# Deferred emission of the per-token sum-of-squares on ScalarE at the end of the first FFN, and ordering of the memory preparation behind the output-weight splits

A Trainium2 kernel in Tile, reviewed for correctness before it was run.

## The reference

~~~python
import math
import jax, jax.numpy as jnp
from jax import lax
import numpy as np
D_MODEL = 1024
BATCH = 1
SEQ = 512
DEPTH = 1
MEM_LEN = 256
EPS = 1e-6
SSD_HEADS = 16
SSD_HEAD_DIM = 64
SSD_WIDTH = SSD_HEADS * SSD_HEAD_DIM
SSD_GROUPS = 4
SSD_STATE = 128
CONV_WIDTH = 4
SSD_CHUNK = 128
CONV_CH = SSD_WIDTH + 2 * SSD_GROUPS * SSD_STATE
DA_HEADS = 8
DA_HEAD_DIM = 64
DA_V_DIM = 2 * DA_HEAD_DIM
DA_WIDTH = DA_HEADS * DA_V_DIM
Q_BLOCK = 128
NUM_BUCKETS = 32
MAX_DISTANCE = 128
IN_SIZES = (SSD_WIDTH, CONV_CH, SSD_HEADS, DA_WIDTH, DA_WIDTH, DA_WIDTH)
IN_WIDTH = SSD_WIDTH + CONV_CH + SSD_HEADS + 3 * DA_WIDTH
MIX_WIDTH = SSD_WIDTH + DA_WIDTH
CROSS_HEADS = 4
CROSS_HEAD_DIM = D_MODEL // CROSS_HEADS
D_FF = 2816
kernel_name = 'hymba_ssd_diffattn_macaron_layer'
def rms_norm(x, w):
    x32 = x.astype(jnp.float32)
    y = x32 * lax.rsqrt(jnp.mean(x32 * x32, axis=-1, keepdims=True) + EPS)
    return y.astype(x.dtype) * w
def swiglu(h, w_in, w_out):
    gate, up = jnp.split(h @ w_in, 2, axis=-1)
    return (jax.nn.silu(gate) * up) @ w_out
def split_sizes(u, sizes):
    idx, acc = [], 0
    for s in sizes[:-1]:
        acc += s
        idx.append(acc)
    return jnp.split(u, idx, axis=-1)
def causal_dwconv(u, w, b):
    y = lax.conv_general_dilated(u, w[:, None, :], window_strides=(1,),
                                 padding=[(CONV_WIDTH - 1, 0)],
                                 dimension_numbers=('NWC', 'WIO', 'NWC'),
                                 feature_group_count=u.shape[-1])
    return y + b
def ssd_scan(xh, dt, a, b_in, c_in):
    bsz, seqlen, nh, hp = xh.shape
    ng, ns = b_in.shape[2], b_in.shape[3]
    r = nh // ng
    nc = seqlen // SSD_CHUNK
    xdt = (xh * dt[..., None]).reshape(bsz, nc, SSD_CHUNK, ng, r, hp)
    la = (dt * a).reshape(bsz, nc, SSD_CHUNK, ng, r)
    bc = b_in.reshape(bsz, nc, SSD_CHUNK, ng, ns)
    cc = c_in.reshape(bsz, nc, SSD_CHUNK, ng, ns)
    la_cum = jnp.cumsum(la, axis=2)
    causal = jnp.tril(jnp.ones((SSD_CHUNK, SSD_CHUNK), dtype=bool))
    seg = la_cum[:, :, :, None] - la_cum[:, :, None, :]
    decay = jnp.exp(jnp.where(causal[None, None, :, :, None, None], seg, -jnp.inf))
    cb = jnp.einsum('bclgn,bcsgn->bclsg', cc, bc)
    y_diag = jnp.einsum('bclsg,bclsgr,bcsgrp->bclgrp', cb, decay, xdt)
    decay_to_end = jnp.exp(la_cum[:, :, -1:] - la_cum)
    chunk_states = jnp.einsum('bclgn,bclgr,bclgrp->bcgrpn', bc, decay_to_end, xdt)
    chunk_decay = jnp.exp(la_cum[:, :, -1])
    def step(state, inp):
        st, dec = inp
        return state * dec[..., None, None] + st, state
    init = jnp.zeros_like(chunk_states[:, 0])
    _, prev = lax.scan(step, init, (jnp.moveaxis(chunk_states, 1, 0),
                                    jnp.moveaxis(chunk_decay, 1, 0)))
    prev = jnp.moveaxis(prev, 0, 1)
    y_off = jnp.einsum('bclgn,bcgrpn,bclgr->bclgrp', cc, prev, jnp.exp(la_cum))
    return (y_diag + y_off).reshape(bsz, seqlen, nh, hp)
def rel_bucket(rel):
    n = jnp.maximum(-rel, 0)
    max_exact = NUM_BUCKETS // 2
    nf = jnp.maximum(n, 1).astype(jnp.float32)
    large = max_exact + (jnp.log(nf / max_exact) / math.log(MAX_DISTANCE / max_exact)
                         * (NUM_BUCKETS - max_exact)).astype(jnp.int32)
    large = jnp.minimum(large, NUM_BUCKETS - 1)
    return jnp.where(n < max_exact, n, large)
def diff_attention(q, k, v, lam, rel_bias):
    bsz, seqlen, nh, _, dh = q.shape
    nb = seqlen // Q_BLOCK
    scale = dh ** -0.5
    qb = jnp.moveaxis(q.reshape(bsz, nb, Q_BLOCK, nh, 2, dh), 1, 0)
    k_pos = jnp.arange(seqlen)
    def block(args):
        q_blk, i = args
        q_pos = i * Q_BLOCK + jnp.arange(Q_BLOCK)
        rel = k_pos[None, :] - q_pos[:, None]
        bias = jnp.transpose(rel_bias[rel_bucket(rel)], (2, 0, 1)).astype(jnp.float32)
        logits = jnp.einsum('bqhcd,bkhcd->bhcqk', q_blk, k,
                            preferred_element_type=jnp.float32) * scale
        logits = logits + bias[None, :, None]
        logits = jnp.where(rel[None, None, None] <= 0, logits, -jnp.inf)
        p = jax.nn.softmax(logits, axis=-1)
        w = p[:, :, 0] - lam * p[:, :, 1]
        return jnp.einsum('bhqk,bkhe->bqhe', w.astype(v.dtype), v,
                          preferred_element_type=jnp.float32)
    out = lax.map(block, (qb, jnp.arange(nb)))
    return jnp.moveaxis(out, 0, 1).reshape(bsz, seqlen, nh, 2 * dh)
def hybrid_mixer(h, w_in, conv_w, conv_b, dt_bias, a_log, d_skip, ssd_norm_w,
                 lq1, lk1, lq2, lk2, subln_w, rel_bias, w_out, lambda_init):
    bsz, seqlen, _ = h.shape
    z, xbc, dt_raw, q, k, v = split_sizes(h @ w_in, IN_SIZES)
    xbc = jax.nn.silu(causal_dwconv(xbc, conv_w, conv_b))
    xs, bs, cs = jnp.split(xbc, [SSD_WIDTH, SSD_WIDTH + SSD_GROUPS * SSD_STATE], axis=-1)
    dt = jax.nn.softplus(dt_raw.astype(jnp.float32) + dt_bias.astype(jnp.float32))
    a = -jnp.exp(a_log.astype(jnp.float32))
    xh = xs.reshape(bsz, seqlen, SSD_HEADS, SSD_HEAD_DIM).astype(jnp.float32)
    y = ssd_scan(xh, dt, a,
                 bs.reshape(bsz, seqlen, SSD_GROUPS, SSD_STATE).astype(jnp.float32),
                 cs.reshape(bsz, seqlen, SSD_GROUPS, SSD_STATE).astype(jnp.float32))
    y = y + d_skip.astype(jnp.float32)[:, None] * xh
    y = y.reshape(bsz, seqlen, SSD_WIDTH) * jax.nn.silu(z.astype(jnp.float32))
    yg = y.reshape(bsz, seqlen, SSD_GROUPS, SSD_WIDTH // SSD_GROUPS)
    yg = yg * lax.rsqrt(jnp.mean(yg * yg, axis=-1, keepdims=True) + EPS)
    y_ssd = yg.reshape(bsz, seqlen, SSD_WIDTH).astype(h.dtype) * ssd_norm_w
    q = q.reshape(bsz, seqlen, DA_HEADS, 2, DA_HEAD_DIM)
    k = k.reshape(bsz, seqlen, DA_HEADS, 2, DA_HEAD_DIM)
    v = v.reshape(bsz, seqlen, DA_HEADS, DA_V_DIM)
    lam = (jnp.exp(jnp.sum(lq1.astype(jnp.float32) * lk1.astype(jnp.float32)))
           - jnp.exp(jnp.sum(lq2.astype(jnp.float32) * lk2.astype(jnp.float32)))
           + lambda_init)
    o = diff_attention(q, k, v, lam, rel_bias)
    o = o * lax.rsqrt(jnp.mean(o * o, axis=-1, keepdims=True) + EPS)
    y_attn = (o.astype(h.dtype) * subln_w * (1.0 - lambda_init)).reshape(bsz, seqlen, DA_WIDTH)
    return jnp.concatenate([y_ssd, y_attn], axis=-1) @ w_out
def memory_cross_attention(h, mem_n, w_cq, w_ck, w_cv, w_co):
    bsz, seqlen, _ = h.shape
    mlen = mem_n.shape[1]
    q = (h @ w_cq).reshape(bsz, seqlen, CROSS_HEADS, CROSS_HEAD_DIM)
    k = (mem_n @ w_ck).reshape(bsz, mlen, CROSS_HEADS, CROSS_HEAD_DIM)
    v = (mem_n @ w_cv).reshape(bsz, mlen, CROSS_HEADS, CROSS_HEAD_DIM)
    logits = jnp.einsum('bqhd,bkhd->bhqk', q, k,
                        preferred_element_type=jnp.float32) * (CROSS_HEAD_DIM ** -0.5)
    p = jax.nn.softmax(logits, axis=-1)
    o = jnp.einsum('bhqk,bkhd->bqhd', p.astype(v.dtype), v).reshape(bsz, seqlen, D_MODEL)
    return o @ w_co
def setup_inputs(seed: int = 0) -> dict:
    key = jax.random.key(seed)
    ks = jax.random.split(key, 32)
    f32 = jnp.float32
    def nrm(k, shape, scale):
        return jax.random.normal(k, shape, f32) * scale
    def gain(k, shape):
        return 1.0 + 0.02 * jax.random.normal(k, shape, f32)
    L = DEPTH
    dt0 = jnp.exp(jax.random.uniform(ks[10], (L, SSD_HEADS), f32,
                                     math.log(1e-3), math.log(1e-1)))
    dt_bias = dt0 + jnp.log(-jnp.expm1(-dt0))
    a_log = jnp.log(jax.random.uniform(ks[11], (L, SSD_HEADS), f32, 1.0, 16.0))
    return {
        'x': jax.random.normal(ks[0], (BATCH, SEQ, D_MODEL), f32),
        'mem': jax.random.normal(ks[1], (BATCH, MEM_LEN, D_MODEL), f32),
        'norm_ffn1_w': gain(ks[2], (L, D_MODEL)),
        'ffn1_w_in': nrm(ks[3], (L, D_MODEL, 2 * D_FF), D_MODEL ** -0.5),
        'ffn1_w_out': nrm(ks[4], (L, D_FF, D_MODEL), D_FF ** -0.5),
        'norm_mix_w': gain(ks[5], (L, D_MODEL)),
        'w_in_mix': nrm(ks[6], (L, D_MODEL, IN_WIDTH), D_MODEL ** -0.5),
        'conv_w': nrm(ks[7], (L, CONV_WIDTH, CONV_CH), CONV_WIDTH ** -0.5),
        'conv_b': nrm(ks[8], (L, CONV_CH), 0.01),
        'dt_bias': dt_bias,
        'a_log': a_log,
        'd_skip': gain(ks[9], (L, SSD_HEADS)),
        'ssd_norm_w': gain(ks[12], (L, SSD_WIDTH)),
        'lambda_q1': nrm(ks[13], (L, DA_HEAD_DIM), 0.1),
        'lambda_k1': nrm(ks[14], (L, DA_HEAD_DIM), 0.1),
        'lambda_q2': nrm(ks[15], (L, DA_HEAD_DIM), 0.1),
        'lambda_k2': nrm(ks[16], (L, DA_HEAD_DIM), 0.1),
        'subln_w': gain(ks[17], (L, DA_V_DIM)),
        'rel_bias': nrm(ks[18], (NUM_BUCKETS, DA_HEADS), 0.2),
        'w_out_mix': nrm(ks[19], (L, MIX_WIDTH, D_MODEL), MIX_WIDTH ** -0.5),
        'norm_cross_w': gain(ks[20], (L, D_MODEL)),
        'norm_mem_w': gain(ks[21], (L, D_MODEL)),
        'w_cq': nrm(ks[22], (L, D_MODEL, D_MODEL), D_MODEL ** -0.5),
        'w_ck': nrm(ks[23], (L, D_MODEL, D_MODEL), D_MODEL ** -0.5),
        'w_cv': nrm(ks[24], (L, D_MODEL, D_MODEL), D_MODEL ** -0.5),
        'w_co': nrm(ks[25], (L, D_MODEL, D_MODEL), D_MODEL ** -0.5),
        'norm_ffn2_w': gain(ks[26], (L, D_MODEL)),
        'ffn2_w_in': nrm(ks[27], (L, D_MODEL, 2 * D_FF), D_MODEL ** -0.5),
        'ffn2_w_out': nrm(ks[28], (L, D_FF, D_MODEL), D_FF ** -0.5),
        'norm_final_w': gain(ks[29], (D_MODEL,)),
    }
def reference(x, mem, norm_ffn1_w, ffn1_w_in, ffn1_w_out, norm_mix_w, w_in_mix,
              conv_w, conv_b, dt_bias, a_log, d_skip, ssd_norm_w,
              lambda_q1, lambda_k1, lambda_q2, lambda_k2, subln_w, rel_bias,
              w_out_mix, norm_cross_w, norm_mem_w, w_cq, w_ck, w_cv, w_co,
              norm_ffn2_w, ffn2_w_in, ffn2_w_out, norm_final_w):
    for l in range(DEPTH):
        lambda_init = 0.8 - 0.6 * math.exp(-0.3 * l)
        x = x + 0.5 * swiglu(rms_norm(x, norm_ffn1_w[l]), ffn1_w_in[l], ffn1_w_out[l])
        x = x + hybrid_mixer(rms_norm(x, norm_mix_w[l]), w_in_mix[l], conv_w[l], conv_b[l],
                             dt_bias[l], a_log[l], d_skip[l], ssd_norm_w[l],
                             lambda_q1[l], lambda_k1[l], lambda_q2[l], lambda_k2[l],
                             subln_w[l], rel_bias, w_out_mix[l], lambda_init)
        x = x + memory_cross_attention(rms_norm(x, norm_cross_w[l]),
                                       rms_norm(mem, norm_mem_w[l]),
                                       w_cq[l], w_ck[l], w_cv[l], w_co[l])
        x = x + 0.5 * swiglu(rms_norm(x, norm_ffn2_w[l]), ffn2_w_in[l], ffn2_w_out[l])
    return rms_norm(x, norm_final_w)
_drawn_inputs = setup_inputs
def setup_inputs(seed=0):
    import zlib
    import numpy as np
    out = dict(_drawn_inputs(seed))
    spreads = {}
    factors = {'norm_ffn1_w': 5.14,
     'conv_b': 7.741,
     'd_skip': 7.157,
     'ssd_norm_w': 5.409,
     'lambda_k1': 3.642,
     'lambda_k2': 3.28,
     'subln_w': 6.868,
     'norm_cross_w': 8.0,
     'norm_mem_w': 8.0,
     'norm_ffn2_w': 8.0,
     'norm_final_w': 2.928}
    for name, (base, spread) in spreads.items():
        noise = np.random.default_rng([zlib.crc32(name.encode()), seed]).standard_normal(out[name].shape)
        drawn = base * np.exp(spread * noise) if base else spread * noise
        out[name] = __import__('jax').numpy.asarray(drawn.astype(out[name].dtype))
    for name, factor in factors.items():
        out[name] = (out[name] * factor).astype(out[name].dtype)
    return out
~~~

## The kernel before

This version passed the check below.

Parts that the change does not touch are left out, as marked.

~~~python
from contextlib import ExitStack, contextmanager
from itertools import chain, islice
import math
import numpy as np
import concourse.bass as bass
import concourse.tile as tile
from concourse import mybir
from concourse.masks import make_identity, make_upper_triangular
F32 = mybir.dt.float32
R32 = mybir.dt.float32r
AF = mybir.ActivationFunctionType
ALU = mybir.AluOpType
AX = mybir.AxisListType
P = 128
T = 512
D = 1024
KT = D // P
NF = 22
MEM = 256
EPS = 1e-6
NPLAIN = 6
THIRDS = ((0, 8), (8, 8), (16, 6))
THIRDS2 = ((0, 6), (6, 8), (14, 8))
NUM_BUCKETS = 32
MAX_DISTANCE = 128
RW = 640
NSLOT = 55
NHALF = 16
LEAD = 4
W = {"h0": 3.4, "hs": 3.3, "hv": 2.08, "hp": 6.75}
W |= {"g0": 8.28, "gc": 0.75, "gx": 0.92, "gb": 2.59, "gs": 0.51, "gt": 2.0, "gd": 6.9, "gy": 0.38, "gq": 11.02, "gn": 6.52}
W |= {"c0": 4.97, "cs": 3.0, "ct": 4.82}
SPLIT, AHEAD = 5, 2
MASKED = 8e30
B11, B12, B21, B22 = range(4)
LAMBDA_INIT = 0.8 - 0.6 * math.exp(-0.3 * 0)
C_FFN1, C_MIX, C_CROSS, C_MEM, C_FFN2, C_SSD = (8 * i for i in range(6))
C_CONVB = 48
C_CONVW = 64
C_SUBLN = 128
C_DSKIP = 129
NPAR = 137
class Order:
# ... lines 44 to 47 left out
    def add(self, gen):
        self.dense.append(gen)
    def spawn(self, gen, after=0.0):
        self.chains.append([self.t + after, gen])
    def step(self, c):
# ... lines 53 to 56 left out
    def run(self):
        blocked = None
        while self.dense or self.chains:
            ready = [c for c in self.chains if c[0] <= self.t]
            if ready:
                self.step(ready[0])
                continue
            if blocked is not None and blocked():
                blocked = None
            if self.dense and blocked is None:
                try:
                    blocked = next(self.dense[0])
# ... lines 69 to 74 left out
def body(tc, a, dbg=None):
# ... lines 76 to 78 left out
    cp = ctx.enter_context(tc.tile_pool(name="cp", bufs=1))
    wp = ctx.enter_context(tc.tile_pool(name="wp", bufs=3))
    sp = ctx.enter_context(tc.tile_pool(name="sp", bufs=NSLOT))
    tiny = ctx.enter_context(tc.tile_pool(name="tiny", bufs=6))
    acc_p = ctx.enter_context(tc.tile_pool(name="accp", bufs=4, space=bass.MemoryType.PSUM))
    aux_p = ctx.enter_context(tc.tile_pool(name="auxp", bufs=4, space=bass.MemoryType.PSUM))
    dram = ctx.enter_context(tc.tile_pool(name="dram", bufs=1, space=bass.MemoryType.DRAM))
# ... lines 86 to 89 left out
    def s2(s, dt=F32, shape=(P, T)):
        if math.prod(shape[1:]) <= T // 2:
            return sp.tile(list(shape), dt, tag="s1", name=nm(s), bufs=NHALF)
        return sp.tile(list(shape), dt, tag="s2", name=nm(s))
    def s4(s):
        return sp.tile([P, 4, T // 2], F32, tag=s, name=nm(s), bufs=1)
    def small(s, n, bufs=None):
        return tiny.tile([P, n], F32, tag=s, name=nm(s), bufs=bufs)
    def acc(s, shape=(P, T)):
        return acc_p.tile(list(shape), F32, tag="acc", name=nm(s))
    def aux(s, shape=(P, T)):
        return aux_p.tile(list(shape), F32, tag="aux", name=nm(s))
    def dump(name, t):
        if dbg and name in dbg:
            nc.sync.dma_start(dbg[name], t.bitcast(F32) if t.dtype == R32 else t)
    last, start, last_sum, recent, newest, newest_mm = [], [], [], [], [], []
    V, S, G = nc.vector, nc.scalar, nc.gpsimd
    od = Order()
    def mm(out, w, x, start, stop):
        od.t += (1 if w.dtype == R32 else 4) * (x.free_size() + 8) / 2400
        newest_mm[:] = [nc.tensor.matmul(out, w, x, start=start, stop=stop).ins]
    def transpose(out, x):
        od.t += 2 * (P + 8) / 2400
        nc.tensor.transpose(out, x, ident)
    def split_into(hi, lo, src, scale=None):
        if scale is None:
            return (
                S.activation(hi, src, AF.Copy),
                V.tensor_tensor(lo, src, hi.bitcast(F32), ALU.subtract),
            )
        return (
            S.activation(hi, src, AF.Copy, scale=scale),
            V.scalar_tensor_tensor(lo, src, scale, hi.bitcast(F32), ALU.mult, ALU.subtract),
        )
    def split(s, src, scale=None, half=False, n=T):
        if half:
            both = s2(s, R32, (P, 2, T // 2))
            hi, lo = both[:, 0], both[:, 1]
        else:
            hi, lo = s2(s + "h", R32, (P, n)), s2(s + "l", R32, (P, n))
        last[:] = [i.ins for i in split_into(hi, lo, src, scale)]
        return hi, lo
    def load_w(src, n=D):
        raw = wp.tile([P, n], F32, tag="wr", name=nm("wr"), bufs=6)
        nc.sync.dma_start(raw, src)
        hi = wp.tile([P, n], R32, tag="wh", name=nm("wh"))
        lo = wp.tile([P, n], R32, tag="wl", name=nm("wl"))
        with ExitStack() as after:
            for i in start:
                after.enter_context(tc.issue_after(i))
            recent[:] = [i.ins for i in split_into(hi, lo, raw)]
        return hi, lo
    @contextmanager
    def behind(ins):
        with ExitStack() as after:
            for i in ins:
                after.enter_context(tc.issue_after(i))
            yield
    H = T // 2
# ... lines 149 to 155 left out
    def sums_in_steps(b11, b21, b22, b12, pair=None):
        s31, s24 = s2("s31"), s2("s24")
        if pair is None:
            V.tensor_tensor(s31[:, :H], b11, b21, ALU.subtract)
            V.tensor_tensor(s31[:, H:], b21, b22, ALU.subtract)
        else:
            V.tensor_tensor(halves(s31), *pair, ALU.subtract)
        V.tensor_tensor(s24[:, :H], s31[:, H:], b11, ALU.subtract)
# ... lines 164 to 166 left out
        s24 = split("s24", s24)
        lo, hi = slice(0, H), slice(H, T)
        yield {S3: hl(s31, lo), S1: hl(s31, hi), S2: hl(s24, lo), S4: hl(s24, hi)}
    def block_sums(k0, gain, blocks):
        fe, fo = s2("fe"), s2("fo")
# ... lines 172 to 174 left out
    def of_halves(even, odd):
        lo, hi = slice(0, H), slice(H, T)
        return {"11": hl(even, lo), "12": hl(odd, lo), "22": hl(odd, hi)}
    def add_product(ps, w, xs, which, first, ks=None):
        wh, wl = w
        n = len(xs)
        for f in range(2):
            out = ps[:, f * H : (f + 1) * H]
            for kp in ks or range(n):
                wc = slice((f * n + kp) * P, (f * n + kp + 1) * P)
                xh, xl = xs[kp][which]
                for j, (a_, b_) in enumerate(((wh, xh), (wh, xl), (wl, xh))):
                    od.t += (H + 32) / 2400
                    newest_mm[:] = [nc.tensor.matmul(out, a_[:, wc], b_, start=first and f == 0 and kp == 0 and j == 0, stop=kp == n - 1 and j == 2, skip_group_check=True).ins]
                yield
    def raw_w(src, *more):
        raw = wp.tile([P, D], F32, tag="wr", name=nm("wr"), bufs=6)
        nc.sync.dma_start(raw, src)
        for m in more:
            last_sum[:] = [G.dma_start(raw, m, accum_op=ALU.add).ins]
        return raw
    def split_w(raw):
        hi = wp.tile([P, D], R32, tag="wh", name=nm("wh"))
        lo = wp.tile([P, D], R32, tag="wl", name=nm("wl"))
        newest[:] = [split_into(hi, lo, raw)[0].ins]
        return hi, lo
    def quad(xs, src, ready, fresh=False):
        b12, b11, b22, b21 = src[0], src[1], src[2], src[3]
        m1 = raw_w(b11)
        if ready:
            t, t2, m2, m7, m3 = raw_w(ready[0]), raw_w(ready[1]), raw_w(b21), raw_w(b12, b22), raw_w(b22)
            t4 = m2
        else:
            t, m3, m2, m7 = raw_w(b12, b11), raw_w(b22), raw_w(b21), raw_w(b12, b22)
            t2 = t4 = t
# ... lines 210 to 214 left out
        if fresh:
# ... lines 216 to 221 left out
            yield from add_product(e_ps, w5, xs, S1, False, range(n - 1, n))
        else:
            yield from add_product(a_ps, w1, xs, "11", True)
            with behind(second):
# ... lines 226 to 257 left out
    par = cp.tile([P, NPAR], F32, name="par")
    nc.sync.dma_start(par, a["par"])
    x, wa = [], []
    for k in range(KT):
        xk = cp.tile([P, T], F32, name=f"x{k}")
# ... lines 263 to 267 left out
    ident = cp.tile([P, P], F32, name="ident")
    make_identity(nc, ident)
    ones = cp.tile([P, P], F32, name="ones")
    V.memset(ones, 1.0)
    ones_r = cp.tile([P, P], R32, name="ones_r")
# ... lines 273 to 275 left out
    mhalf = cp.tile([P, 4], F32, name="mhalf")
    V.memset(mhalf, -0.5)
    euler = cp.tile([P, 1], F32, name="euler")
    V.memset(euler, math.e)
    tri = cp.tile([P, P], F32, name="tri")
    make_upper_triangular(nc, tri, val=1.0)
    triq = cp.tile([P, P], F32, name="triq")
# ... lines 283 to 289 left out
    def row_of(col, nb, first, second):
        ch = tiny.tile([P, nb], R32, tag="ch", name=nm("ch"))
# ... lines 292 to 301 left out
    class Stat:
# ... lines 303 to 306 left out
        def add(self, xk):
            if self.acc is None:
                self.acc = s2("nacc", shape=(P, self.n))
                S.activation(self.acc, xk, AF.Square)
            else:
                sq = s2("nsq", shape=(P, self.n))
                S.activation(sq, xk, AF.Square)
# ... lines 314 to 341 left out
    def gated(pg, pu, row, th, odd):
# ... lines 343 to 345 left out
        if odd:
            V.tensor_tensor(th[:, 3], pu[:, :H], gate[:, :H], ALU.mult)
            V.tensor_tensor(th[:, 2], pu[:, H:], gate[:, H:], ALU.mult)
        else:
            V.tensor_tensor(th[:, 0:2], halves(pu), halves(gate), ALU.mult)
    def ffn_quads(xs, wq, st, nq, made, places, sums=None, fresh=False):
        for q in range(nq):
            for out in quad(xs, next(wq), next(sums) if sums else None, fresh and q == 0):
                if out is None:
                    yield
# ... lines 356 to 365 left out
    BY_BLOCK = slice(0, None, 3), slice(1, 3)
    def block_tiles(g, n):
        def steps(th, blocks, apart):
            b11 = [s2("g11" + p_, R32, (P, H)) for p_ in "hl"]
            split_into(*b11, th[:, 0])
            blocks["11"] = tuple(b11)
            yield apart
            for sums in sums_in_steps(*(th[:, i] for i in range(4)), pair=(th[:, 0:2], th[:, 1:3])):
                blocks |= sums or {}
                yield apart
            raw = split("g", th[:, 2:4].rearrange("p a b -> p (a b)"))
            lo, hi = slice(0, H), slice(H, T)
            blocks |= {"22": hl(raw, lo), "12": hl(raw, hi)}
        def made(th):
            g.append({})
            if len(g) < n:
                od.spawn(steps(th, g[-1], 2.9), 2.9)
            else:
                for _ in steps(th, g[-1], 0.0):
                    pass
        return made
    def ffn_first(h, wa):
        ps = [acc("pa"), aux("pa"), acc("pa"), aux("pa")]
        for k in range(KT):
            for n in range(4):
                mm3(ps[n], wa[k], h[k], k == 0, k == KT - 1, wc=slice(n * P, (n + 1) * P))
            yield
        yield ps[0], ps[2]
        yield ps[1], ps[3]
    def ffn1(h, wa, at_out, each, done):
        xs = []
        wq, plain = iter(a["f1q"]), a["f1i"]
        def by_token():
            for k in range(KT):
                nc.sync.dma_start(x[k], a["xt"][k])
                yield 0.5
        for ti, (_, nf) in enumerate(THIRDS):
            g = []
            nq = nf // 2
            made = block_tiles(g, nq)
            if ti == 0:
                th, f = s4("th"), 0
                for ps in ffn_first(h, wa):
                    if ps is None:
                        yield
                    else:
                        gated(*ps, st1.row, th, f)
                        f += 1
                made(th)
                col4, ncol4 = small("col4", 4, bufs=1), small("ncol4", 4, bufs=1)
                V.tensor_scalar(col4, st1.col, 0.5, None, ALU.mult)
                V.tensor_scalar(ncol4, st1.col, -0.5, None, ALU.mult)
                for n in range(NPLAIN - 2):
                    blocks = of_halves(h[2 * n], h[2 * n + 1])
                    b11 = tuple(s2("h11" + p_, R32, (P, H)) for p_ in "hl")
                    for to, of in zip(b11, blocks["11"]):
                        S.activation(to, of.bitcast(F32), AF.Copy)
                    xs.append(block_sums(2 * n, C_FFN1, blocks | {"11": b11}))
                    pg, pu = acc("pg"), acc("pu")
                    yield from proj(pg, load_w(plain[n][0]), h)
                    yield from proj(pu, load_w(plain[n][1]), h)
                    if n % 2 == 0:
                        th = s4("th")
                    gated(pg, pu, st1.row, th, n % 2)
                    if n % 2:
                        made(th)
                h.clear()
                od.spawn(by_token(), 8.0)
                nq -= NPLAIN // 2
            yield from ffn_quads(xs, wq, st1, nq, made, BY_BLOCK)
            at_out(ti)
            yield from out_blocks(a[f"f1b{ti}"], None, g, col4, ncol4, each if ti == len(THIRDS) - 1 else None)
        done()
        banks = [acc, aux, acc, aux]
        yield from turn(1, banks)
        yield from turn(0, banks)
    st1 = Stat()
    h1, wa_s = [], []
    for k in range(KT):
        h1.append(make_h(k, C_FFN1))
        wa_s.append(split("wa", wa[k]))
    start.extend(last)
    with tc.issue_after(start[0]):
        for k in range(KT):
            st1.add(x[k])
    st_mix, h = Stat(), []
    def beside(ti):
        if ti == 0:
            od.spawn(lambdas())
        elif ti == 2:
            od.spawn(prepare())
            od.spawn(memory_in(hm), 1.0)
    squares = small("squares", 8, bufs=1)
    def square(tb, n):
        junk = s2("junk")
        S.activation(junk, x[4 * n + tb], AF.Square, accum_out=squares[:, 4 * n + tb : 4 * n + tb + 1])
    def fin1():
        od.spawn(normed(st_mix, C_MIX, h, squares), 2.0)
        od.spawn(block_sums_in_dram(), 10.0)
    od.spawn(st1.finish(), 18.0)
    od.add(ffn1(h1, wa_s, beside, square, fin1))
    nlam = cp.tile([P, 1], F32, name="nlam")
    wsub = cp.tile([P, 1], F32, name="wsub")
    dskh = cp.tile([P, 8], F32, name="dskh")
    rel_d = dram.tile([8, RW], F32, name="rel_d")
    rel_z = dram.tile([8, P, RW + 1], F32, name="rel_z")
    def lambdas():
        lamv = cp.tile([P, 4, 64], F32, name="lamv")
        nc.sync.dma_start(lamv, a["lam"].partition_broadcast(P))
        yield 8.0
        lamp = small("lamp", 64, bufs=2)
        lsum = small("lsum", 2, bufs=1)
        for j in range(2):
            V.tensor_tensor(lamp, lamv[:, 2 * j, :], lamv[:, 2 * j + 1, :], ALU.mult)
            V.reduce_sum(lsum[:, j : j + 1], lamp, axis=AX.X)
        yield 4.0
        lexp = small("lexp", 2, bufs=1)
        G.tensor_tensor(lexp, euler[:, 0:1].to_broadcast([P, 2]), lsum, ALU.pow)
        yield 4.0
        V.tensor_tensor(nlam, lexp[:, 1:2], lexp[:, 0:1], ALU.subtract)
        V.tensor_scalar(nlam, nlam, -LAMBDA_INIT, None, ALU.add)
        V.tensor_scalar(wsub, par[:, C_SUBLN : C_SUBLN + 1], 1.0 - LAMBDA_INIT, None, ALU.mult)
        V.tensor_scalar(dskh, par[:, C_DSKIP : C_DSKIP + 8], 0.5, None, ALU.mult)
    def prepare():
        rel_sb = small("rel_sb", 8, bufs=1)[:NUM_BUCKETS]
        nc.sync.dma_start(rel_sb, a["rel_bias"])
        hot = [s2("hot", shape=(NUM_BUCKETS, H)) for _ in range(2)]
        for i in range(2):
            nc.sync.dma_start(hot[i], a["hot"][:, i * H : (i + 1) * H])
        rel_far = small("rel_far", 64, bufs=1)[:8]
        V.memset(rel_far, MASKED)
        yield 9.0
        prel = aux("prel", (8, T))
        for i in range(2):
            mm(prel[:, i * H : (i + 1) * H], rel_sb, hot[i], True, True)
        for c in range(T, RW, 64):
            S.dma_start(rel_d[:, c : c + 64], rel_far)
        yield 1.5
        for i in range(2):
            S.activation(hot[i][:8], prel[:, i * H : (i + 1) * H], AF.Copy, scale=-8.0)
        yield 2.0
        for i in range(2):
            S.dma_start(rel_d[:, i * H : (i + 1) * H], hot[i][:8])
        yield 6.0
        S.dma_start(rel_z[:, :, :RW], rel_d[:, None, :].to_broadcast([8, P, RW]))
    def bc_c(t):
        return t[:, None, :].to_broadcast([P, 4, 16])
    def flat(t):
        return t.rearrange("p a b -> p (a b)")
    def col64(s):
        return cp.tile([P, 4, 16], F32, name=s)
    cum, cdec, dend, dth = col64("cum"), col64("cdec"), col64("dend"), col64("dth")
    cum_d = dram.tile([64, P], F32, name="cum_d")
    def steps_dense():
        wdt = s2("wdt", shape=(P, KT, 16))
        nc.sync.dma_start(wdt, a["wdt"])
        wdts = s2("wdts", R32, (P, KT, 2, 16))
        S.activation(wdts[:, :, 0, :], wdt, AF.Copy)
        V.tensor_tensor(wdts[:, :, 1, :], wdt, wdts[:, :, 0, :].bitcast(F32), ALU.subtract)
        pdt = acc("pdt", (32, T))
        for k in range(KT):
            for j in range(2):
                mm(pdt, wdts[:, k].rearrange("p a b -> p (a b)"), h[k][j], k == 0 and j == 0, k == KT - 1 and j == 1)
            yield
        od.spawn(steps(pdt), 0.0)
    def steps(pdt):
        dtf = s2("dtf", shape=(32, T))
        S.activation(dtf, pdt, AF.Copy)
        ii = s2("ii", shape=(32, 16))
        nc.gpsimd.dma_start(ii, a["ii"])
        hb = s2("hb", shape=(P, 2, 16))
        nc.gpsimd.dma_start(hb, a["hb"].partition_broadcast(P))
        yield 4.5
        pdk = aux("pdk", (P, 4, 16))
        for c in range(4):
            mm(pdk[:, c, :], dtf[:, c * P : (c + 1) * P], ii, True, True)
        dtr, dta, dtz, dte, dtp, la = (s2("dt", shape=(P, 4, 16)) for _ in range(6))
        V.tensor_tensor(dtr, pdk, bc_c(hb[:, 0]), ALU.add)
        S.activation(dta, dtr, AF.Abs)
        S.activation(dte, dta, AF.Exp, scale=-1.0)
        V.tensor_scalar(dtz, dte, 2.0, None, ALU.add)
        V.reciprocal(dtz, dtz)
        V.tensor_tensor(dtz, dtz, dte, ALU.mult)
        V.tensor_tensor(dte, dtz, dtz, ALU.mult)
        V.tensor_scalar(dtp, dte, 1.0 / 19, None, ALU.mult)
        for n in range(17, 2, -2):
            V.scalar_tensor_tensor(dtp, dtp, 1.0 / n, dte, ALU.add, ALU.mult)
# ... lines 553 to 582 left out
    def values(hg):
        pv = [acc("pv") for _ in range(4)]
        for kk in range(4):
            w = load_w(a["wv"][hg, kk])
            if kk < 3:
                order = [(k2, tb) for k2 in range(2) for tb in range(4)]
            else:
                order = [(k2, tb) for tb in range(4) for k2 in range(2)]
            for k2, tb in order:
# ... lines 592 to 599 left out
    def queries_keys(hd):
# ... lines 601 to 609 left out
        kq = split("k", pk)
        od.spawn(head(hd, q, kq, biases.pop(hd)), W["h0"])
    def head(hd, q, kq, bias):
        es, w0, w1 = {}, {}, {}
# ... lines 614 to 637 left out
        def turn(j):
# ... lines 639 to 642 left out
            if n <= T // 2:
                both = s2("wt", R32, (P, 2, n))
                w0[j], w1[j] = both[:, 0], both[:, 1]
            else:
                w0[j], w1[j] = s2("wt", R32, (P, n)), s2("wt", R32, (P, n))
            split_into(w0[j], w1[j], pt[:, :n])
        for s in range(6):
            if s < 4:
# ... lines 651 to 690 left out
    def out_attn(hg, o0, o1, prep=False):
# ... lines 692 to 694 left out
        for o in range(o0, o1):
            po = acc("pm")
            yield from proj(po, ws.get(o) or load_w(a["woa"][hg, o], 4 * P), heads)
            V.tensor_tensor(x[o], x[o], po, ALU.add)
            if prep and len(wcv) < 2:
                wcv.append(load_w(a["wcv"][len(wcv)]))
        if o1 == KT:
# ... lines 702 to 718 left out
    def group_dense(g):
        bc, xs, zs = [], [], []
        if g == 3:
            od.spawn(memory_prep(hm2, 3.0, 4, nc.gpsimd), 1.0)
        yield from xbc_tile(8 + g, bc)
        yield from xbc_tile(12 + g, bc)
        for j in range(2):
            yield from xbc_tile(2 * g + j, xs)
        od.spawn(group(g, bc[0], bc[1], xs, zs), W["g0"])
        for j in range(2):
            ps = acc("pz")
# ... lines 730 to 736 left out
    def group(g, bt, ct, xs, zs):
# ... lines 738 to 767 left out
        for c in range(3):
# ... lines 769 to 771 left out
            if c == 0:
                S.activation(sc, pst, AF.Copy)
            else:
                V.tensor_tensor(
                    sc.rearrange("p (h e) -> p h e", e=64),
# ... lines 777 to 785 left out
        for j in range(2):
# ... lines 787 to 789 left out
            for hh in range(2):
# ... lines 791 to 797 left out
                V.tensor_tensor(r, r, cbm, ALU.mult)
            yield W["gd"] + (W["gt"] if j == 0 else 0.0)
            pf = aux("pf")
            with behind(list(newest_mm)):
# ... lines 802 to 846 left out
    def memory_in(dst):
# ... lines 848 to 852 left out
        for k in range(KT):
            mk = mem[k // 2][:, k % 2]
            with behind(recent):
                st_mem.add(mk)
                dst.append(split("hm", mk, par[:, C_MEM + k : C_MEM + k + 1], True))
# ... lines 858 to 860 left out
    def memory_prep(dst, apart=2.0, ahead=KT, queue=nc.sync):
        mem = [memory_tile(k, queue) for k in range(ahead)]
        for k in range(KT):
            if k + ahead < KT:
                mem.append(memory_tile(k + ahead, queue))
            with behind(recent):
                dst.append(split("hm", mem[k], par[:, C_MEM + k : C_MEM + k + 1], True))
            yield apart
    def memory_keys():
# ... lines 870 to 875 left out
        hm.clear()
        od.spawn(keys_apart(pairs), 1.0)
        yield lambda: len(h) == KT
    def keys_apart(pairs):
        for ps in pairs:
            kf = s2("ckf", shape=(P, 2, MEM))
            V.tensor_tensor(kf, ps, st_mem.row[:, None, :].to_broadcast([P, 2, MEM]), ALU.mult)
            hi, lo = (s2("ck", R32, (P, 2, MEM)) for _ in range(2))
            split_into(hi, lo, kf)
            ck.extend((hi[:, j], lo[:, j]) for j in range(2))
            yield 2.5
    def memory_values():
# ... lines 888 to 891 left out
        for k in range(KT - 2):
            w = wcv[k] if k < len(wcv) else load_w(a["wcv"][k])
            for tb, n in banks:
                part(k, w, tb, n)
# ... lines 896 to 920 left out
    def upd_c(o, po):
# ... lines 922 to 925 left out
        if o == KT - 1:
            h.clear()
            od.spawn(islice(st_c.finish(), 1), 3.0)
    hm, hm2 = [], []
    od.add(memory_keys())
# ... lines 931 to 948 left out
    def cross_dense(hd):
# ... lines 950 to 952 left out
        q = [split("cq", ps[j], 0.0625) for j in range(2)]
        od.spawn(cross(hd, q), W["c0"])
    def cross(hd, q):
        pth = [None, None]
# ... lines 957 to 964 left out
                mx = small("cmx", 2)
                V.tensor_reduce(mx, ps, axis=AX.X, op=ALU.max, negate=True)
                col = st_c.col[:, 2 * s : 2 * s + 2]
                V.tensor_tensor(mx, mx, col, ALU.mult)
                sm = small("csm", 2)
                e = es[s] = s2("ce", shape=(P, 2, MEM))
                for i in range(2):
                    S.activation(e[:, i], ps[:, i], AF.Exp, bias=mx[:, i : i + 1], scale=col[:, i : i + 1], accum_out=sm[:, i : i + 1])
                rc = small("crc", 2)
                V.reciprocal(rc, sm)
                for i in range(2):
                    V.tensor_scalar(e[:, i], e[:, i], rc[:, i : i + 1], None, ALU.mult)
                yield W["cs"]
            if s > 0:
                e = es[s - 1]
                pt = aux("cpt", (P, 2, 2 * P))
                for kb in range(2):
                    for i in range(2):
                        transpose(pt[:, kb, i * P : (i + 1) * P], e[:, i, kb * P : (kb + 1) * P])
                pth[s - 1] = split("pth", pt.rearrange("p a b -> p (a b)"))
                yield W["ct"]
        for j in range(2):
            po = aux("pco")
            f = 2 * hd + j
            for i2 in range(2):
                for kb in range(2):
                    mm3(po[:, i2 * 256 : i2 * 256 + 256], cv[kb][f // 4], pth[i2], kb == 0, kb == 1, wc=slice((f % 4) * P, (f % 4 + 1) * P), xc=slice(kb * 256, kb * 256 + 256))
            oc[f] = split("oc", po)
    st_2, xs_2, half = Stat(), [], {}
    def upd_2(o, po):
        V.tensor_tensor(x[o], x[o], po, ALU.add)
        gain = par[:, C_FFN2 + o : C_FFN2 + o + 1]
        if o % 2:
            h, l = split("hm", x[o], gain)
            half["12"], half["22"] = hl((h, l), slice(0, H)), hl((h, l), slice(H, T))
            xs_2.append(block_sums(o - 1, C_FFN2, dict(half)))
        else:
            half["11"] = [s2("h11" + p_, R32, (P, H)) for p_ in "hl"]
            split_into(*half["11"], x[o][:, :H], gain)
        st_2.add(x[o])
        dump(f"x3_{o}", x[o])
        if o == 4:
            od.spawn((0.5 for _ in turn(0)), 1.0)
        if o == KT - 1:
            od.spawn(st_2.finish(8.0), 5.0)
    for hd in range(4):
        od.add(cross_dense(hd))
    od.add(out_proj(oc, a["wco"], lambda: all(y is not None for y in oc), upd_2))
    def turn(n, banks=None):
        pt = [bank("pxf") for bank in banks or [aux] * 4]
        for j in range(4):
            for tb in range(4):
                transpose(pt[tb][:, j * P : (j + 1) * P], x[4 * n + j][:, tb * P : (tb + 1) * P])
        for tb in range(4):
            S.activation(x[4 * n + tb], pt[tb], AF.Copy)
            yield
    isum = [[dram.tile([P, D], F32, name=f"isum{g}{t}") for t in range(2)] for g in range(NF // 2)]
    wsum = [[dram.tile([P, nf // 2 * T], F32, name=f"wsum{c}{t}") for t in range(4)] for c, (_, nf) in enumerate(THIRDS2)]
    def block_sums_in_dram():
        jobs = []
        for c, (f0, nf) in enumerate(THIRDS2):
            gs = range(f0 // 2, (f0 + nf) // 2)
            jobs += [(isum[g][0], a["f2q"][g][0], a["f2q"][g][1]) for g in gs]
            jobs += [(isum[g][1], a["f2q"][g][2], isum[g][0]) for g in gs]
            blocks, sums = a[f"f2b{c}"], wsum[c]
            for t, (to, more) in enumerate(((blocks[B12], blocks[B11]), (blocks[B12], blocks[B22]), (blocks[B22], sums[0]), (blocks[B21], sums[2]))):
                for k in range(0, nf // 2 * T, D):
                    ks = slice(k, min(k + D, nf // 2 * T))
                    jobs.append((sums[t][:, ks], to[:, ks], more[:, ks]))
        for n in range(len(jobs) + LEAD):
            if n < len(jobs):
                nc.sync.dma_start(jobs[n][0], jobs[n][1])
                yield 5.0
            if n >= LEAD:
                to, _, more = jobs[n - LEAD]
                G.dma_start(to, more, accum_op=ALU.add, max_dma_last_dim=4 * D)
                yield 9.0
    def out_blocks(blocks, sums, g, col4, ncol4, each=None, finale=None, clean=True):
        n = len(g)
        parts = [(k, min(k + 2, n)) for k in range(0, n, 2)]
        def fetch(of, part):
            raw = wp.tile([P, (part[1] - part[0]) * T], F32, tag="wr", name=nm("wr"), bufs=6)
            nc.sync.dma_start(raw, of[:, part[0] * T : part[1] * T])
            return raw
        def weights(of, part, raw=None):
            if raw is None:
                raw = of(part) if callable(of) else fetch(of, part)
            w = raw.shape[1]
            hi = wp.tile([P, w], R32, tag="wh", name=nm("wh"))
            lo = wp.tile([P, w], R32, tag="wl", name=nm("wl"))
            split_into(hi, lo, raw)
            return hi, lo
        def some(ps, w, which, part, t, first):
            ts = slice(t * P, (t + 1) * P)
            for k in range(*part):
                (wh, wl), (gh, gl) = w, g[k][which]
                ws = slice((k - part[0]) * T, (k - part[0] + 1) * T)
                for j, (a_, b_) in enumerate(((gh, wh), (gl, wh), (gh, wl))):
                    od.t += (T + 8) / 2400
                    newest_mm[:] = [nc.tensor.matmul(ps, a_[:, ts], b_[:, ws], start=first and k == 0 and j == 0, stop=k == n - 1 and j == 2, skip_group_check=True).ins]
                yield
        def product(ps, of, which, first=False):
            for part in parts:
                w = weights(of, part)
                for t in range(2):
                    yield from some(ps[t], w, which, part, t, first)
        def update(tb, half_, src, sign=1, done=True):
            col = (col4 if sign > 0 else ncol4)[:, tb : tb + 1]
            V.scalar_tensor_tensor(x[4 * half_ + tb], src, col, x[4 * half_ + tb], ALU.mult, ALU.add)
            if each is not None and done:
                each(tb, half_)
        bank = [acc, aux]
        a_ps = [bank[t]("oa") for t in range(2)]
        e_ps = [bank[t]("oe") for t in range(2)]
        b_ps = [bank[t]("ob") for t in range(2)]
        if clean:
            nc.tensor.matmul(b_ps[1], ones_r, ones_r[:, None, :].to_broadcast([P, 4, P]), start=True, stop=True)
        t_raw = {}
        def added(of, more):
            def make(part):
                raw = fetch(of, part)
                G.dma_start(raw, more[:, part[0] * T : part[1] * T], accum_op=ALU.add)
                return raw
            return make
        def t1(part):
            t_raw[part] = added(blocks[B12], blocks[B11])(part)
            return t_raw[part]
        def t2(part):
            more = fetch(blocks[B22], part)
            V.tensor_tensor(t_raw[part], t_raw[part], more, ALU.add)
            return t_raw[part]
        def b21(part):
            later[part] = fetch(blocks[B21], part)
            return later[part]
        later = {}
        here = sums is None
        if here:
            sums = [t1, added(blocks[B12], blocks[B22]), t2, lambda part: t_raw[part]]
        both = [product(a_ps, blocks[B11], "11", True), product(e_ps, sums[0], S1, True)]
        for _ in parts:
            for m in both:
                for _ in range(2 * 2):
                    if next(m, 1) is None:
                        yield
        for m in both:
            yield from m
        u2 = []
        for t in range(2):
            S.activation(b_ps[t], a_ps[t], AF.Copy)
        for t in range(2):
            update(t + 2, 1, e_ps[t], 1, False)
        yield from product(b_ps, sums[2], S2)
        for t in range(2):
            u2.append(s2("u2"))
            S.activation(u2[t], b_ps[t], AF.Copy)
            V.tensor_tensor(e_ps[t], e_ps[t], u2[t], ALU.subtract)
        yield from product(a_ps, b21 if here else blocks[B21], "12")
        for part in later:
            V.tensor_tensor(t_raw[part], t_raw[part], later[part], ALU.add)
        later.clear()
        for t in range(2):
            update(t, 0, a_ps[t])
        yield from product(b_ps, sums[1], S3)
        for t in range(2):
            update(t + 2, 1, b_ps[t], -1)
        if finale is None:
            yield from product(e_ps, blocks[B22], S4)
            for t in range(2):
                update(t, 1, e_ps[t])
            yield from product(b_ps, sums[3], "22")
            for t in range(2):
                update(t + 2, 0, b_ps[t])
            return
        with tc.manual_schedule(engines={mybir.EngineType.DVE, mybir.EngineType.Activation}):
            yield from at_last(parts, blocks, sums, e_ps, b_ps, fetch, weights, some, update, finale)
    def at_last(parts, blocks, sums, e_ps, b_ps, fetch, weights, some, update, store):
        first, second = parts
        s4, t4 = ([fetch(of, part) for part in parts] for of in (blocks[B22], sums[3]))
        ws = [weights(None, part, raw) for part, raw in zip(parts, s4)]
        wt = [weights(None, first, t4[0])]
        for w, part in zip(ws, parts):
# ... lines 1146 to 1158 left out
    def ffn2():
# ... lines 1160 to 1162 left out
        def norm(tb, n):
# ... lines 1164 to 1166 left out
            if tb not in sq:
                V.tensor_scalar(v, ss, 1.0 / D, EPS, ALU.mult, ALU.add)
            else:
                V.scalar_tensor_tensor(v, ss, 1.0 / D, sq[tb], ALU.mult, ALU.add)
            V.tensor_tensor(xt, xt, gain[n], ALU.mult)
# ... lines 1172 to 1176 left out
        def store(tb):
# ... lines 1178 to 1180 left out
            nc.sync.dma_start(a["out"][tb][:, T:], x[4 + tb])
            (nc.sync if tb < 3 else S).dma_start(a["out"][tb][:, :T], x[tb])
        for c, (_, nf) in enumerate(THIRDS2):
            g = []
# ... lines 1185 to 1191 left out
            if at_end:
                for n in range(2):
                    gain.append(s2("gain"))
                    G.dma_start(gain[n], a["final"][n].partition_broadcast(P))
            yield from out_blocks(a[f"f2b{c}"], wsum[c], g, col4, ncol4, *((norm, store) if at_end else (None, None)), clean=c == 0)
    od.add(turn(1))
    od.add(ffn2())
# ... lines 1199 to 1209 left out
def layout(i):
# ... lines 1211 to 1219 left out
    for n, s in (("1", "ffn1"), ("2", "ffn2")):
        wi = tiles(i[f"{s}_w_in"][0]).reshape(2 * NF, P, KT // 2, 2, P)
        f0 = NPLAIN if n == "1" else 0
        quads = [
            np.stack([wi[u + f : u + f + 2, :, :, k].transpose(1, 0, 2, 3).reshape(P, D) for k in range(2) for u in (NF, 0)])
# ... lines 1225 to 1229 left out
        wo = i[f"{s}_w_out"][0]
        for t, (f0, nf) in enumerate(THIRDS if n == "1" else THIRDS2):
            part = wo[f0 * P : (f0 + nf) * P]
            part = part.reshape(nf // 2, 2, P, 2, T).transpose(1, 3, 2, 0, 4)
# ... lines 1234 to 1262 left out
def kernel(**inputs):
# ... lines 1264 to 1267 left out
    for name, v in layout({k: np.asarray(v) for k, v in inputs.items()}).items():
        arrays[f"in_{name}"] = v
        aps[name] = nc.dram_tensor(f"in_{name}", v.shape, mybir.dt.from_np(v.dtype), kind="ExternalInput").ap()
    aps["out"] = nc.dram_tensor("out", (4, P, D), F32, kind="ExternalOutput").ap()
# ... lines 1272 to 1276 left out
~~~

## The change

The squares that feed the mixer norm are no longer traced right after each residual update. Each becomes a small chain that is emitted about one block product later, so that ScalarE first serves the weight splits the next matmuls need; the last two are emitted at once so the norm finds them. The output-block weight loader also records its latest split in `recent`, so the memory normalisation in `memory_in` queues behind current weight work instead of an old split.

~~~diff
--- before.py
+++ after.py
@@ -456,10 +456,13 @@
             od.spawn(prepare())
             od.spawn(memory_in(hm), 1.0)
     squares = small("squares", 8, bufs=1)
     def square(tb, n):
+        od.spawn(square_of(tb, n), 0.0 if n == 0 and tb > 1 else 4.0)
+    def square_of(tb, n):
         junk = s2("junk")
         S.activation(junk, x[4 * n + tb], AF.Square, accum_out=squares[:, 4 * n + tb : 4 * n + tb + 1])
+        yield 0.0
     def fin1():
         od.spawn(normed(st_mix, C_MIX, h, squares), 2.0)
         od.spawn(block_sums_in_dram(), 10.0)
     od.spawn(st1.finish(), 18.0)
@@ -1051,9 +1054,9 @@
                 raw = of(part) if callable(of) else fetch(of, part)
             w = raw.shape[1]
             hi = wp.tile([P, w], R32, tag="wh", name=nm("wh"))
             lo = wp.tile([P, w], R32, tag="wl", name=nm("wl"))
-            split_into(hi, lo, raw)
+            recent[:] = [i.ins for i in split_into(hi, lo, raw)]
             return hi, lo
         def some(ps, w, which, part, t, first):
             ts = slice(t * P, (t + 1) * P)
             for k in range(*part):
~~~

## The check

The check is the build for the chip, then a run in the instruction-level simulator with its race detector on. The run must end, and the outputs must be finite and agree with the reference within bounds. The ways it can end:

A. it passes
B. a data race: two accesses to the same memory (SBUF, PSUM or DRAM) that nothing orders, a PSUM bank conflict among them
C. a semaphore race: a wait that different increments can meet, or an increment or clear that is not ordered with a wait and can change what the wait sees
D. deadlock or hang: instructions wait on each other for ever, whether the build finds the cycle, the simulator stops, or the run times out
E. NaN or inf turns up in an output or on the way
F. wrong values: finite, but they differ from the reference by more than the check allows
G. a read of memory that was never written or still holds another tile's data, or an access out of bounds
H. the build refuses the kernel: no space, an operand or instruction that the hardware rules do not allow, or a check of the builder such as low-precision accumulation
I. the chip stops the program with an error

## The review, before the run

**What orders the moved instruction.** Semaphores follow the order in which instructions are traced. A Square traced after an overwrite of `x` is therefore correctly ordered behind that overwrite and reads the new data, with no race reported. Trace order comes from `Order.run`, which steps a chain only between two `next(self.dense[0])` calls and only once `c[0] <= self.t`.

**Who overwrites x.** After the last `out_blocks`, `ffn1` calls `done()` and then `turn(1, banks)` and `turn(0, banks)`. `turn` traces 16 transposes and then `S.activation(x[4 * n + tb], pt[tb], AF.Copy)`, and only afterwards yields. So `x[4]` is overwritten before the first yield of `turn(1)`.

**Counting time.** The last third has `nf = 6`, so `n = 3`. A product is 3 k × 2 t × 3 matmuls of `(T + 8) / 2400`, which is 6 × 0.65 = 3.9. Call T0 the time of `update(t, 1, e_ps[t])`.
- `square(0, 1)` and `square(1, 1)` are spawned for T0 + 4.0.
- The product with `sums[3]` follows; its last yield is at T0 + 3.9, where neither chain is ready.
- The next `next()` runs without a yield through `update(2, 0)`, `update(3, 0)`, `done()`, the 16 transposes (+1.81) and the copy into `x[4]`.
- At T0 + 5.71 the four pending squares are traced. `square_of(0, 1)` now reads `x[4]` after the transpose.

Column 4 of `squares` then sums 512 tokens of one feature per partition instead of 512 features of one token. The result is finite and of similar size, but wrong by several percent for tokens 0 to 127. That puts a few percent into the mixer norm's input. The cross attention has gains of 8 on both sides, so its logits have a spread near 64 and amplify the error. The three-term splits suggest a tight tolerance.

**What could rescue it.** Another chain would have to add at least 0.1 to `od.t` inside the 3.9 window. `prepare` ends near 18.5 after `at_out`, while T0 is near 24.3. `memory_in` and the memory statistic may issue matmuls about then, but their delays are in lines not shown. This is the main doubt.

**The other squares.**
- (0, 0) and (1, 0) have three further products after their delay starts before the end. Safe.
- (2, 1) and (3, 1) have the products with `blocks[B22]` and `sums[3]`, 7.8 in total, against 4.0. Safe.
- (1, 1) is traced after the first yield of `turn(1)`, before the copy into `x[5]`. Safe.
- (2, 0) and (3, 0) have delay 0.0 and are traced before `turn(0)` starts. Safe.
- `normed` is due at T0 + 5.9 and stands behind the squares in the chain list, so it finds all eight columns written. No unwritten read.

**The `recent` change.**
- `split_into` returns two instructions with `.ins`, as `load_w` already uses. Safe.
- `behind(recent)` adds edges only to instructions traced earlier, and here the matmuls that read a `wh`/`wl` tile are all traced before the split that takes its slot, so it makes no cycle with the three `wh`/`wl` slots. Safe.
- In the second FFN it only rewrites a Python list in the code shown.

**Slots and banks.** `junk` is an `s2` tile released after one instruction, and the move adds no long-lived tile. No PSUM tile changes. Shapes and dtypes are as before. The accumulator output still covers one column per call.

The least trusted place is the 4.0 delay for `square(0, 1)` against a 3.9 product followed by `turn(1)`.

A 36%, B 1%, C 1%, D 3%, E 1%, F 55%, G 2%, H 1%, I 0%.

Forecast: F

## The result

The version gave wrong values.

~~~text
output 0 (1, 512, 1024): relative error 1.245e-01 (under 2e-2 is asked for); farthest at (0, 105, 126): -3.3777740001678467 for -9.067693710327148
~~~

## The repair

A later version passed the same check. Against the failing version:

~~~diff
--- before.py
+++ after.py
@@ -451,19 +451,22 @@
     st_mix, h = Stat(), []
     def beside(ti):
         if ti == 0:
             od.spawn(lambdas())
         elif ti == 2:
             od.spawn(prepare())
             od.spawn(memory_in(hm), 1.0)
     squares = small("squares", 8, bufs=1)
     def square(tb, n):
-        od.spawn(square_of(tb, n), 0.0 if n == 0 and tb > 1 else 4.0)
+        if n == 0 and tb > 1:
+            list(square_of(tb, n))
+        else:
+            od.spawn(square_of(tb, n), 2.0)
     def square_of(tb, n):
         junk = s2("junk")
         S.activation(junk, x[4 * n + tb], AF.Square, accum_out=squares[:, 4 * n + tb : 4 * n + tb + 1])
         yield 0.0
     def fin1():
         od.spawn(normed(st_mix, C_MIX, h, squares), 2.0)
         od.spawn(block_sums_in_dram(), 10.0)
     od.spawn(st1.finish(), 18.0)
     od.add(ffn1(h1, wa_s, beside, square, fin1))
~~~

## Why

The fault is the delay in `od.spawn(square_of(tb, n), 0.0 if n == 0 and tb > 1 else 4.0)`, applied to `square(0, 1)` and `square(1, 1)`. It lets the Square over `x[4]` be traced after `turn(1)` has replaced the contents of `x[4]`.

**Order of events.** Let T0 be the value of `od.t` when `update(t, 1, e_ps[t])` spawns these two chains. They become ready at T0 + 4.0.
- Only `yield from product(b_ps, sums[3], "22")` follows. In the last third `n` is 3, so it makes 3 × 2 = 6 yields. Each advances the clock by 3 × 520 / 2400 = 0.65, and the last yield comes at T0 + 3.9.
- In the lines shown, `Order.run` steps a chain only when `c[0] <= self.t`, and only between two calls of `next(self.dense[0])`. At T0 + 3.9 neither chain is ready, by 0.1.
- The next call runs without a yield through the last two updates, `done()`, the 16 transposes of `turn(1, banks)` (16 × 0.1133 = 1.81) and `S.activation(x[4 * n + tb], pt[tb], AF.Copy)` for `x[4]`. Only then does it yield, at T0 + 5.71.
- The Square for `squares[:, 4]` is traced now. Dependencies follow trace order, so it is correctly ordered after the copy. No race is reported; it simply reads the new data.

**What the column then holds.** The tile's partitions have become features and its columns tokens. The accumulator output sums along the free dimension (the Trainium skill, "ScalarE activation tables: per-element evaluation and per-set limits"). Column 4 therefore holds sums over 512 tokens of one feature, where `normed` is given it for 512 features of one token. The norm scale of token block 0, tokens 0 to 127, is finite but wrong. The farthest element, `(0, 105, 126)`, is in that block.

**The repair.** `od.spawn(square_of(tb, n), 2.0)` cures the fault. The chains are ready at T0 + 2.0, so they are traced no later than the fourth yield (T0 + 2.6) of the last product, before `turn(1)` begins. Extra clock from other chains could only bring this forward. The read now precedes the overwrite in trace order, so the cure is real and nothing is hidden from the check.

`list(square_of(tb, n))` for the last two squares is not needed by this count. With delay 0.0 they were traced at the first yield of `turn(1)`, while `x[2]` and `x[3]` are overwritten only by `turn(0)`. Tracing them at once removes their reliance on that yield. The `recent[:]` line in `weights` stays in the passing version and has no part in the fault.

**What stays open.** No run changes the delay alone, and no dump of `squares` is shown. The body of `normed` and parts of `memory_in` and `Order` are left out, so the use of column 4 and the absence of extra clock in the 3.9 window are inferred. The size of the scale error, a few percent by estimate, is not measured, and its growth to 1.245e-01 is not traced; a sharp cross-attention softmax is a plausible amplifier, not run.

## On a chip

The same wrong values would appear on a chip, with no error raised. The Square is placed and synchronised after the copy into `x[4]`, so the hardware would faithfully sum the transposed tile; this rests on the code's trace order and no chip run is shown.

## The review in hindsight

The review was right. The deciding step was comparing the delay with the remaining work in the same clock: "its last yield is at T0 + 3.9, where neither chain is ready", followed by seeing that the next `next()` reaches the copy into `x[4]` before it yields. It also explained why the race detector would stay quiet, and it cleared the other seven squares with the same count.

It left 36% for a pass, mainly because another chain might add 0.1 to `od.t` inside the window. That doubt rested on lines left out and was fairly stated. The failure, with its farthest element in tokens 0 to 127, fits no such rescue.

One wording is loose: "a few percent into the mixer norm's input". The input `x` is intact; it is the norm's scale for those tokens that is wrong. This does not affect the forecast.

## What to carry to other kernels

When an instruction is moved into a deferred chain, find the next write to each tile it reads and count, in the scheduler's own clock, whether the chain is certain to be traced before that write. Look for long stretches without a yield, since a chain that misses its last chance by 0.1 is traced only after the whole stretch. Dependencies that follow trace order will order a late read behind the overwrite, so a race detector has no unordered access to report there, and such a fault has to be found by reading the trace order or by comparing values.
